# A change to a kernel

A Trainium2 kernel in Tile. Each change is traced through the code before it is run; then its result is given, and at the end why.

## The inputs

From the reference program:

~~~python
D_MODEL = 1024
BATCH = 1
SEQ = 256
DEPTH = 1
GRID_W = 64
CTX_LEN = 256
HEAD_DIM = 64
A_HEADS = 8
A_KV_HEADS = 2
A_GROUP = A_HEADS // A_KV_HEADS
A_WIDTH = A_HEADS * HEAD_DIM
B_HEADS = 4
B_V_DIM = 2 * HEAD_DIM
B_WIDTH = B_HEADS * B_V_DIM
N_BRANCH = 2
A_Q_COLS = A_HEADS * HEAD_DIM
A_KV_COLS = A_KV_HEADS * HEAD_DIM
B_QK_COLS = B_HEADS * 2 * HEAD_DIM
IN_SPLIT = [A_Q_COLS, A_KV_COLS, A_KV_COLS, B_QK_COLS, B_QK_COLS, B_WIDTH, D_MODEL, D_MODEL]
IN_COLS = sum(IN_SPLIT)
IN_OFFSETS = [int(v) for v in np.cumsum(IN_SPLIT)[:-1]]
ROPE_THETA = 10000.0
AXIS_PAIRS = HEAD_DIM // 4
Q_BLOCK = 128
N_EXPERTS = 32
TOP_K = 4
D_EXPERT = D_MODEL
SWIGLU_LIMIT = 7.0
SWIGLU_ALPHA = 1.702
MOE_BLOCK = 128
N_MOD = 6
EPS = 1e-6
SUBLN_EPS = 1e-5
N_HEADS_SB = 8
N_HEADS_FOX = 8
N_HEADS_MOBA = 8
BRANCH_WIDTH = 8 * HEAD_DIM
N_BRANCH_2 = 3
D_FF = 4 * D_MODEL
MOBA_BLOCK = 256
MOBA_TOPK = 3
MOBA_Q_CHUNK = 32
RMS_EPS = 1e-6
NEG_INF = -1e30
FORGET_BIAS_INIT = 2.0
def setup_inputs(seed=0):
    out = dict(first_inputs(seed))
    for name, value in second_inputs(seed + 1).items():
        if name != "x":
            out[name + "_2"] = value
    return out
def setup_inputs(seed=0):
    import zlib
    import numpy as np
    out = dict(_drawn_inputs(seed))
    spreads = {}
    factors = {'norm_attn': 4.557,
     'q_norm_a': 8.0,
     'k_norm_a': 8.0,
     'q_norm_b': 6.902,
     'k_norm_b': 7.443,
     'lambda_q1': 4.374,
     'lambda_q2': 181.104,
     'lambda_k2': 4.676,
     'subln_b': 3.871,
     'router_b': 3.994,
     'b_gate': 8.0,
     'b_up': 8.0,
     'b_down': 8.0,
     'norm_mix_2': 4.473,
     'norm_mlp_2': 9.299,
     'norm_final_2': 19.997}
    for name, (base, spread) in spreads.items():
        noise = np.random.default_rng([zlib.crc32(name.encode()), seed]).standard_normal(out[name].shape)
        drawn = base * np.exp(spread * noise) if base else spread * noise
        out[name] = __import__('jax').numpy.asarray(drawn.astype(out[name].dtype))
    for name, factor in factors.items():
        out[name] = (out[name] * factor).astype(out[name].dtype)
    return out
~~~

## The kernel

This version passes the check below. Parts that the changes do not touch are left out, as marked.

~~~python
from contextlib import ExitStack
import numpy as np
import concourse.bass as bass
import concourse.tile as tile
from concourse import mybir
F32 = mybir.dt.float32
F32R = mybir.dt.float32r
BF = mybir.dt.bfloat16
I32 = mybir.dt.int32
U32 = mybir.dt.uint32
AF = mybir.ActivationFunctionType
OP = mybir.AluOpType
AX = mybir.AxisListType
PSUM = bass.MemoryType.PSUM
D = 1024
T = 256
NE = 32
CAP = 64
NPAIR = NE // 2
SLOTS = 12
EXTRA = 3
def host_constants():
# ... lines 23 to 39 left out
    moe = np.concatenate([iota, eid, base], axis=1)
    after = (p[:, None] > p[None, :]).astype(np.float32)
# ... lines 42 to 51 left out
    return {
        "k_ident": ident,
        "k_rope": np.ascontiguousarray(rope, dtype=np.float32),
        "k_moe": np.ascontiguousarray(moe, dtype=np.float32),
# ... lines 56 to 64 left out
def build(tc, I, out, dbg=None, stop=None):
# ... lines 66 to 68 left out
    def pool(name, bufs=1, st=None, **kw):
        return (st or es).enter_context(tc.tile_pool(name=name, bufs=bufs, **kw))
# ... lines 71 to 74 left out
    def dump(key, ap):
        if dbg and key in dbg:
            nc.sync.dma_start(out=dbg[key], in_=ap)
# ... lines 78 to 81 left out
    small = pool("small", bufs=4)
    whp = pool("whp", bufs=3)
    ring = pool("ring", bufs=SLOTS)
    psp = pool("psp", bufs=8, space=PSUM)
    def bank(which="a", dt=F32, shape=(128, 512)):
        return psp.tile(list(shape), dt, name="bank_" + which, tag="bank")
# ... lines 88 to 93 left out
    def add(key, src, view=None):
        def load(t):
            nc.sync.dma_start(out=t[:, :].rearrange("p (k n) -> p k n", n=src.shape[2]), in_=src)
        specs.append((key, load))
    def add_cols(key, w, c0, ada=(0, 0)):
        src = feat(w, c0, 512)
        for h in range(2):
            add((key, h), src[:, 4 * h:4 * h + 4])
            add_ada(ada[h])
            ada_after[(key, h)] = ada[h]
    def add_rows(key, w, r0):
        src = w[r0:r0 + 512].rearrange("(k p) n -> p k n", p=128)
        for h in range(2):
            add((key, h), src[:, 2 * h:2 * h + 2])
    ada_src = [sl["w_ada"][:, 2048 * g:2048 * g + 2048].rearrange("(k p) n -> p k n", p=128) for g in range(3)]
    ada_todo = [(g, k) for g in (1, 2) for k in range(8)]
    def add_ada(n):
        for _ in range(n):
# ... lines 112 to 114 left out
    def add_oab(key, c0):
# ... lines 116 to 122 left out
        specs.append(((key, 0), load))
        add((key, 1), ob[:, c0:c0 + 512].rearrange("(i p) n -> p i n", p=128))
# ... lines 125 to 152 left out
    for p in range(NPAIR + 1):
        if p < NPAIR:
            add_exp("gate", p, 0)
            add_exp("up", p, 0)
        if p > 0:
            add_exp("down", p - 1, 0)
            add_exp("down", p - 1, 1)
        if p < NPAIR:
            add_exp("gate", p, 1)
            add_exp("up", p, 1)
    for n, c0 in (("a", 0), ("b", 1536), ("c", 3080)):
        add_cols(("k2", n), sl["w_in_2"], c0 + 512)
# ... lines 165 to 182 left out
    def fill():
        while len(live) < room[0] and nxt[0] < len(specs):
            key, load = specs[nxt[0]]
            nxt[0] += 1
            src = ring
            if extra and len(in_extra) < EXTRA and key[0] in ("gate", "up", "down"):
                src = extra[0]
                in_extra.add(key)
            live[key] = src.tile([128, 2048], F32, name="w", tag="w")
            load(live[key])
    def free(key):
        live.pop(key)
        in_extra.discard(key)
# ... lines 196 to 199 left out
    def big(name):
        return ring.tile([128, 2048], F32, name=name, tag="w")
    def big3(name, a):
        return big(name).rearrange("p (a b) -> p a b", a=a)
    dense_keys = ["qa", "kva", "kb", "qb", "vb"] + [("g1", c) for c in range(4)] + [("oab", 0), ("oab", 1), ("wo", 0), ("wo", 1)]
    n1 = 4 * len(dense_keys)
    for n in "abc":
        dense_keys += [("k2", n), ("q2", n), ("v2", n)]
# ... lines 208 to 215 left out
    quarters = []
    half_order = [("qa", 0), ("kva", 0), ("qa", 1), ("kva", 1)]
    for key, hq in half_order + [(key, h) for key in dense_keys[2:] for h in range(2)]:
        for q in (2 * hq, 2 * hq + 1):
            if key == "kva":
                quarters.append(((key, 0), q * 512, 512, q == 3))
            else:
                quarters.append(((key, q // 2), (q % 2) * 1024, 1024, q % 2 == 1))
    split = {}
    nsplit = [0]
    limit = [n1]
    def ensure_split(upto):
        while nsplit[0] < min(upto, limit[0]):
            i = nsplit[0]
            key, o, n, last = quarters[i]
            if key not in live:
                break
            t = live[key]
            wh = whp.tile([128, 1024], F32, name="wh", tag="wh")
            S.activation(r32(wh[:, :n]), t[:, o:o + n], AF.Copy)
            wl = whp.tile([128, 1024], F32, name="wl", tag="wl")
            V.tensor_tensor(r32(wl[:, :n]), t[:, o:o + n], wh[:, :n], op=OP.subtract)
            split[i] = (wh[:, :n], wl[:, :n])
            nsplit[0] += 1
            if last:
                free(key)
    qi = [0]
    bg = []
    def pump(n=1):
        for _ in range(n):
            if bg:
                bg.pop(0)()
    def flush():
        while bg:
            bg.pop(0)()
    def next_quarter(key):
        i = qi[0]
        assert quarters[i][0][0] == key
        ensure_split(i + 3)
        return split.pop(i)
    ada_step = []
    def done_quarter():
        key = quarters[qi[0]][0]
        last = quarters[qi[0]][3]
        qi[0] += 1
        if last:
            for _ in range(ada_after.get(key, 0)):
                ada_step[0]()
    def mm3(o, sh, sl_, mh, ml, first, last):
        PE.matmul(o, r32(sh), r32(mh), start=first, stop=False)
        PE.matmul(o, r32(sh), r32(ml), start=False, stop=False)
        PE.matmul(o, r32(sl_), r32(mh), start=False, stop=last)
    def dense_tok(key, stats, ps, n, steps=1, qs=range(4), packed=False):
        for q in qs:
            wh, wl = next_quarter(key)
            wh = wh.rearrange("p (k n) -> p k n", n=n)
            wl = wl.rearrange("p (k n) -> p k n", n=n)
            kq = wh.shape[1]
            for ti, (hi, lo) in enumerate(stats):
                for k in range(kq):
                    j = q * kq + k
                    mm3(ps[ti], hi(j), lo(j), wh[:, k], wl[:, k], j == 0 and not (packed and ti % 2),
# ... lines 278 to 285 stand in the diff
            for m in range(4):
                for k in range(2):
                    j = 2 * q + k
                    o = ps[m // 2][:, m % 2]
                    c = slice(128 * m, 128 * m + 128)
                    PE.matmul(o, r32(wh[:, k, c]), r32(hi[:, j]), start=j == 0 and m % 2 == 0, stop=False)
                    PE.matmul(o, r32(wh[:, k, c]), r32(lo[:, j]), start=False, stop=False)
                    PE.matmul(o, r32(wl[:, k, c]), r32(hi[:, j]), start=False, stop=j == 7 and m % 2 == 1)
            done_quarter()
            pump(steps)
    def rsqrt(ss, n, scale, eps, out=None):
        dims = [128] + list(n if isinstance(n, tuple) else (n,))
        def tl(nm, dt=F32):
            return small.tile(dims, dt, name=nm, tag=f"{nm}{len(dims)}")
        m, i, y, t = tl("rs_m"), tl("rs_i", I32), tl("rs_y"), tl("rs_t")
        V.tensor_scalar(out=m, in0=ss, scalar1=scale, scalar2=eps, op0=OP.mult, op1=OP.add)
        V.tensor_scalar(out=i, in0=m.bitcast(I32), scalar1=1, scalar2=None, op0=OP.logical_shift_right)
        V.tensor_scalar(out=y.bitcast(I32), in0=i, scalar1=-1.0, scalar2=float(0x5F3759DF), op0=OP.mult, op1=OP.add)
        V.tensor_scalar(out=m, in0=m, scalar1=-0.5, scalar2=None, op0=OP.mult)
        if n == 2:
            o = out if out is not None else y
            for k in range(3):
                for c in range(2):
                    c = slice(c, c + 1)
                    V.scalar_tensor_tensor(out=t[:, c], in0=y[:, c], scalar=y[:, c], in1=m[:, c], op0=OP.mult,
                                           op1=OP.mult)
                for c in range(2):
                    c = slice(c, c + 1)
                    V.scalar_tensor_tensor(out=(o if k == 2 else y)[:, c], in0=t[:, c], scalar=1.5, in1=y[:, c],
                                           op0=OP.add, op1=OP.mult)
            return o
        for _ in range(3):
            V.tensor_tensor(t, y, y, op=OP.mult)
            V.tensor_tensor(t, t, m, op=OP.mult)
            V.scalar_tensor_tensor(out=y, in0=t, scalar=1.5, in1=y, op0=OP.add, op1=OP.mult)
        return y
    x_sb = keep.tile([128, 2, D], F32, name="x_sb")
    ident = keep.tile([128, 128], F32, name="ident")
    ones = keep.tile([128, 128], F32, name="ones")
    cols = keep.tile([128, 96], F32, name="cols")
    mod = keep.tile([128, 3, 4, 4, 2], F32, name="mod")
    gm_b = keep.tile([128, D], F32, name="gm_b")
    kc = keep.tile([128, 256], F32, name="kc")
    iota, eid, ebase = kc[:, 0:64], kc[:, 64:160], kc[:, 160:256]
    kh = keep.tile([128, 512], BF, name="kh")
# ... lines 331 to 335 left out
    def part_sq(parts, tt, h, src):
        junk = whp.tile([128, 1024], F32, name="junk", tag="wh")
        S.activation(junk[:, :src.shape[1]], src, AF.Square, accum_out=parts[:, tt, h:h + 1])
    def new_parts():
        return small.tile([128, 2, 2], F32, name="parts", tag="parts")
    def part_rstd(parts, out=None):
        ss = small.tile([128, 2], F32, name="ss", tag="ss")
        V.tensor_tensor(ss, parts[:, :, 0], parts[:, :, 1], op=OP.add)
# ... lines 344 to 348 left out
    def feat_split(g, gcol, hi, lo):
        ps = bank("a", shape=(128, 2, T))
        transposed(ps, 2 * g, x_sb)
        for j in (2 * g, 2 * g + 1):
            aj = gcol[:, j:j + 1]
            S.activation(r32(hi[:, j]), ps[:, j % 2], AF.Copy, scale=aj)
            V.scalar_tensor_tensor(out=r32(lo[:, j]), in0=ps[:, j % 2], scalar=aj, in1=hi[:, j],
                                   op0=OP.mult, op1=OP.subtract)
    def row_rstd(src):
        ss = small.tile([128, 2], F32, name="ss", tag="ss")
        for tt in range(2):
# ... lines 360 to 362 left out
    def feat_norm(xn, a, b, hi, lo, tmp_pool, groups, eng):
        for g in groups:
            ps = bank("a", shape=(128, 2, T))
            transposed(ps, 2 * g, xn)
            for j in (2 * g, 2 * g + 1):
                tmp = tmp_pool.tile([128, T], F32, name="fn_t", tag="fn_t")
                last = S.activation(r32(hi[:, j]), ps[:, j % 2], AF.Identity, bias=b[:, j:j + 1],
# ... lines 370 to 372 left out
                eng.tensor_tensor(r32(lo[:, j]), tmp, hi[:, j], op=OP.subtract)
# ... lines 374 to 379 left out
    def split_out(hi, lo, src, scale=None):
        if scale is None:
            S.activation(r32(hi), src, AF.Copy)
            V.tensor_tensor(r32(lo), src, hi, op=OP.subtract)
        else:
            S.activation(r32(hi), src, AF.Copy, scale=scale)
            V.scalar_tensor_tensor(out=r32(lo), in0=src, scalar=scale, in1=hi, op0=OP.mult, op1=OP.subtract)
    def body():
        S.preload_act_table_set("exp_and_others")
        ph = phase()
        p1 = pool("p1", st=ph)
        pp = pool("pp", bufs=2, st=ph)
        hi_t = p1.tile([128, 8, T], F32, name="hi_t")
        lo_t = p1.tile([128, 8, T], F32, name="lo_t")
        rwa = p1.tile([128, 8, 32], F32, name="rwa")
        rbr = p1.tile([1, 32], F32, name="rbr")
        xc = big3("xc", 2)
        rows = p1.tile([96, 128], F32, name="rows")
        nc.sync.dma_start(out=x_sb, in_=sl["x"].rearrange("(t p) d -> p t d", p=128))
# ... lines 399 to 414 left out
        ps = bank("b")
        PE.transpose(ps[:, :96], rows, ident[:96, :96])
        V.tensor_copy(cols, ps[:, :96])
# ... lines 418 to 420 left out
        S.activation(sg, cols[:, 0:16], AF.Exp, scale=-1.0)
        V.tensor_scalar(out=sg, in0=sg, scalar1=1.0, scalar2=None, op0=OP.add)
        V.reciprocal(sg, sg)
        for r in range(2):
            V.tensor_tensor(ada_s[:, :, r], cols[:, 8 * r:8 * r + 8], sg[:, 8 * r:8 * r + 8], op=OP.mult)
        xn = big3("xn", 2)
        rx = row_rstd(x_sb)
        for tt in range(2):
            G.tensor_scalar(out=xn[:, tt], in0=x_sb[:, tt], scalar1=rx[:, tt:tt + 1], scalar2=1.0,
# ... lines 430 to 444 left out
        def ada_first(s):
# ... lines 446 to 462 left out
            for f in range(2):
                b0 = 48 + 8 * f + 4 * s
                V.tensor_tensor(mod0[:, f, 4 * s:4 * s + 4].rearrange("p (q i) r -> p q i r", q=2), v[:, f, :, :, 0:2],
                                cols[:, b0:b0 + 4].rearrange("p (q i) -> p q i", q=2).unsqueeze(3)
                                .to_broadcast([128, 2, 2, 2]), op=OP.add)
            js = slice(4 * s, 4 * s + 4)
            for r in range(2):
                V.scalar_tensor_tensor(out=ab[:, 2 * r, js], in0=mod0[:, 1, js, r], scalar=1.0,
                                       in1=cols[:, 16 + 4 * s:20 + 4 * s], op0=OP.add, op1=OP.mult)
                V.tensor_copy(ab[:, 2 * r + 1, js], mod0[:, 0, js, r])
        def ada_one():
# ... lines 474 to 489 left out
            bias = cols[:, 48 + 16 * g:64 + 16 * g].rearrange("p (c i) -> p i c", c=4)
# ... lines 491 to 510 left out
        chi = big3("chi", 8)
        clo = big3("clo", 8)
        set_room(6)
        last = feat_norm(xn, ab[:, 0], ab[:, 1], hi_t, lo_t, small, (0, 1), V)
        with tc.issue_after(last.ins):
            rc = row_rstd(xc)
        for tt in range(2):
            G.tensor_scalar(out=xc[:, tt], in0=xc[:, tt], scalar1=rc[:, tt:tt + 1], scalar2=1.0,
                            op0=OP.mult, op1=OP.mult)
        def stat(hi, lo, tt):
            s = slice(128 * tt, 128 * tt + 128)
            return (lambda j: hi[:, j, s], lambda j: lo[:, j, s])
        tiles4 = [stat(hi_t, lo_t, 0), stat(hi_t, lo_t, 1), stat(chi, clo, 0), stat(chi, clo, 1)]
        tiles2 = tiles4[:2]
        kva = big("kva")
        va = kva[:, 0:512].rearrange("p (k n) -> p k n", k=4)
        ka_t = kva[:, 512:1024]
        vb = big3("vb", 4)
        kb_t = big3("kb_t", 4)
        qq = big("qq").rearrange("p (w i t) -> p w i t", w=2, i=4)
# ... lines 531 to 537 left out
        def rope_apply(src, nh, k, tt, dst, vw=None, pd=None):
# ... lines 539 to 623 left out
        ya = big("ya").rearrange("p (w i t) -> p w i t", w=2, i=4)
# ... lines 625 to 678 left out
        def attend_b():
            units = [(h, qt) for h in range(4) for qt in range(2)]
            st = {}
            def score(u, m):
# ... lines 683 to 687 left out
                if m == 0:
                    st[u] = (pr, rl)
                else:
                    p0, r0 = st[u]
                    G.tensor_scalar(out=pr, in0=pr, scalar1=rl, scalar2=nlam, op0=OP.mult, op1=OP.mult)
                    V.scalar_tensor_tensor(out=p0, in0=p0, scalar=r0, in1=pr, op0=OP.mult, op1=OP.add)
                    st[u] = p0
            def trans(u):
                h, qt = units[u]
                pr = st.pop(u)
# ... lines 698 to 702 left out
                st[u] = at_
            def pv(u):
                h, qt = units[u]
                at_ = st.pop(u)
# ... lines 707 to 722 left out
            def fin1():
                yb_sb = late["sb"]
                late["yb"] = big("yb").rearrange("p (w i t) -> p w i t", w=2, i=4)
# ... lines 726 to 744 left out
        psq = [bank("a") for _ in range(2)]
        dense_tok("qa", tiles2, psq, 512, qs=(0, 1))
        feat_norm(xc, ab[:, 2], ab[:, 3], chi, clo, small, (0, 1), G)
        pk = [bank("a") for _ in range(2)]
        ps = [pk[ti // 2][:, 256 * (ti % 2):256 * (ti % 2) + 256] for ti in range(4)]
        dense_tok("kva", tiles4, ps, 256, qs=(0, 1), packed=True)
        ada_first(1)
        feat_norm(xn, ab[:, 0], ab[:, 1], hi_t, lo_t, small, (2, 3), V)
        dense_tok("qa", tiles2, psq, 512, qs=(2, 3))
# ... lines 754 to 757 left out
        bg.extend(f[2:])
        dense_tok("kva", tiles4, ps, 256, qs=(2, 3), packed=True)
        flush()
        for tt in range(4):
# ... lines 762 to 765 left out
        bg.extend(f[4:])
        ps = [bank("a") for _ in range(4)]
# ... lines 768 to 772 left out
        bg.extend(f[4:])
        ps = [bank("a") for _ in range(2)]
# ... lines 775 to 779 left out
        bg.extend(f[2:])
        ps = [bank("a") for _ in range(4)]
        dense_tok("vb", tiles4, ps, 512)
        flush()
        for tt in range(4):
# ... lines 785 to 811 left out
        for nm in ("b_gate", "b_up"):
            o = b3[nm]
            t = big("bt")
# ... lines 815 to 824 left out
        tg = [big3(f"tg{k}", 8) for k in range(2)]
        bg.extend(attend_a())
        bg.extend(attend_b())
        for c in range(4):
            ps = [bank("a", shape=(128, 2, T)) for _ in range(2)]
            dense_feat(("g1", c), hi_t, lo_t, ps, steps=3)
# ... lines 831 to 842 left out
        for h in range(2):
            pso = [bank("a", shape=(128, 2, T)) for _ in range(2)]
            psq = [bank("b", shape=(128, 2, T)) for _ in range(2)]
            key = ("oab", h)
            for q in range(4):
                wh, wl = next_quarter(key)
# ... lines 849 to 861 left out
            for b in range(2):
                j = 4 * h + 2 * b
                m1 = pp.tile([128, 2, T], F32, name="m1", tag="pexp")
                m2 = pp.tile([128, 2, T], F32, name="m2", tag="pexp1")
                V.scalar_tensor_tensor(out=m1, in0=tg[0][:, j:j + 2], scalar=1.0, in1=pso[b], op0=OP.add, op1=OP.mult)
                V.scalar_tensor_tensor(out=m2, in0=tg[1][:, j:j + 2], scalar=1.0, in1=psq[b], op0=OP.add, op1=OP.mult)
                V.tensor_tensor(m1, m1, m2, op=OP.add)
                split_out(hi_t[:, j:j + 2], lo_t[:, j:j + 2], m1, 0.5)
        V.scalar_tensor_tensor(out=v42(abm[:, 0]), in0=mod_vec(4, 0), scalar=1.0, in1=v42(cols[:, 24:32]),
                               op0=OP.add, op1=OP.mult)
        V.tensor_copy(v42(abm[:, 1]), mod_vec(3, 0))
        V.tensor_tensor(rwa, rw, abm[:, 0].unsqueeze(2).to_broadcast([128, 8, 32]), op=OP.mult)
        shb = whp.tile([128, 8, 128], F32, name="shb", tag="wl")
        V.tensor_copy(shb, abm[:, 1].unsqueeze(2).to_broadcast([128, 8, 128]))
        ps = bank("b", shape=(128, 32))
        PE.matmul(ps, ones[0:1, :], rbr, start=True, stop=False)
        for j in range(8):
            PE.matmul(ps, shb[:, j], rw[:, j], start=False, stop=j == 7)
        V.tensor_copy(rbb, ps)
        parts = new_parts()
        pl = bank("b", shape=(128, 2, 32))
        def router(h):
            xt = whp.tile([128, 4, T], F32, name="xt", tag="wh")
            def t(b):
                def run():
                    ps = bank("b", shape=(128, 2, T))
                    transposed(ps, 4 * h + 2 * b, x_sb)
                    (V.tensor_copy if b else S.copy)(xt[:, 2 * b:2 * b + 2], ps)
                return run
            def m():
                for k in range(4):
                    j = 4 * h + k
                    for tt in range(2):
                        PE.matmul(pl[:, tt], xt[:, k, 128 * tt:128 * tt + 128], rwa[:, j],
                                  start=j == 0 and tt == 0, stop=j == 7 and tt == 1)
            return [t(0), t(1), m]
        for h in range(2):
            ps = [bank("a") for _ in range(2)]
            dense_tok(("wo", h), tiles2, ps, 512)
            for tt in range(2):
                s = slice(512 * h, 512 * h + 512)
                m1 = pp.tile([128, 512], F32, name="m1", tag="pexp")
                V.tensor_tensor(m1, ps[tt], ga_b[:, s], op=OP.mult)
                V.tensor_tensor(x_sb[:, tt, s], x_sb[:, tt, s], m1, op=OP.add)
                part_sq(parts, tt, h, x_sb[:, tt, s])
            bg.extend(router(h))
        flush()
        dump("x1", x_sb)
# ... lines 910 to 919 stand in the diff
        m2 = pool("m2", bufs=2, st=ph)
        extra.append(pool("more", bufs=EXTRA, st=ph))
        set_room(SLOTS + EXTRA)
        rr = m1.tile([128, 2], F32, name="rr")
        part_rstd(parts, rr)
        lg = m1.tile([128, 2, 32], F32, name="lg")
        for tt in range(2):
            V.scalar_tensor_tensor(out=lg[:, tt], in0=pl[:, tt], scalar=rr[:, tt:tt + 1], in1=rbb,
                                   op0=OP.mult, op1=OP.add)
        mx = m1.tile([128, 2, 8], F32, name="tmx")
        ix = m1.tile([128, 2, 8], U32, name="tix")
        xf = m1.tile([128, 2, 8], F32, name="txf")
        pr = m1.tile([128, 2, 4], F32, name="tpr")
        sm = m1.tile([128, 2, 2], F32, name="tsm")
        eq = m2.tile([128, 2, 4, 32], F32, name="teq", tag="sc")
        wt = m1.tile([128, 2, 32], F32, name="wt")
        for tt in range(2):
            V.max(out=mx[:, tt], in_=lg[:, tt])
        V.tensor_tensor(pr, mx[:, :, 0:4], mx[:, :, 0:1].to_broadcast([128, 2, 4]), op=OP.subtract)
        S.activation(pr, pr, AF.Exp)
        for tt in range(2):
            V.max_index(out=ix[:, tt], in_max=mx[:, tt], in_values=lg[:, tt])
        V.tensor_copy(xf, ix)
        V.tensor_tensor(eq, iota[:, :32].unsqueeze(1).unsqueeze(1).to_broadcast([128, 2, 4, 32]),
                        xf[:, :, 0:4].unsqueeze(3).to_broadcast([128, 2, 4, 32]), op=OP.is_equal)
        sel_b = m1.tile([128, 2, 32], BF, name="sel_b")
        with nc.allow_low_precision(reason="at most one of the four is 1, the others are 0"):
            V.tensor_reduce(out=sel_b, in_=eq.rearrange("p t k e -> p t e k"), axis=AX.X, op=OP.add)
        pp_ = bank("b", shape=(128, 2, 32))
        PE.matmul(pp_[:, 0], strict_b, sel_b[:, 0], start=True, stop=True)
        PE.matmul(pp_[:, 1], ones_b, sel_b[:, 0], start=True, stop=False)
        PE.matmul(pp_[:, 1], strict_b, sel_b[:, 1], start=False, stop=True)
        pos = m1.tile([128, 2, 32], F32, name="pos")
        V.scalar_tensor_tensor(out=pos, in0=pp_, scalar=1.0, in1=sel_b, op0=OP.add, op1=OP.mult)
        V.tensor_scalar(out=pos, in0=pos, scalar1=-1.0, scalar2=None, op0=OP.add)
        def token_weights():
            V.tensor_reduce(out=sm[:, :, 0], in_=pr, axis=AX.X, op=OP.add)
            V.reciprocal(sm[:, :, 1], sm[:, :, 0])
            V.tensor_tensor(pr, pr, sm[:, :, 1:2].to_broadcast([128, 2, 4]), op=OP.mult)
            V.tensor_tensor(eq, eq, pr.unsqueeze(3).to_broadcast([128, 2, 4, 32]), op=OP.mult)
            V.tensor_reduce(out=wt, in_=eq.rearrange("p t k e -> p t e k"), axis=AX.X, op=OP.add)
            dump("wt", wt)
            t = m1.tile([128, 2, 32], F32, name="w3t")
            V.tensor_copy(w3[:, :, 0], wt)
            V.tensor_tensor(t, wt, w3[:, :, 0], op=OP.subtract)
# ... lines 965 to 978 left out
        def prep2(p):
# ... lines 980 to 982 left out
            for g in range(8 // n):
                ps = bank("a", shape=(128, n, 2 * CAP))
                for k in range(n):
                    j = n * g + k
                    for tt in range(2):
                        PE.matmul(ps[:, k], x_sb[:, tt, 128 * j:128 * j + 128],
# ... lines 989 to 1035 left out
        acc = [[bank("b") for _ in range(2)] for _ in range(2)]
# ... lines 1037 to 1048 left out
        for tt in range(2):
# ... lines 1050 to 1053 left out
        def expert_mm(nm, p, h, lhs, bias):
            ps = bank("a")
            if bias is not None:
                PE.matmul(ps, sel3[:, 2 * p:2 * p + 2].rearrange("p e s -> p (e s)"),
                          b3[bias][:, 512 * h:512 * h + 512], start=True, stop=False)
            for jh in range(2):
                w = [live[(nm, p, h, jh, ab)].rearrange("p (j n) -> p j n", j=4) for ab in range(2)]
                for jj in range(4):
                    j = 4 * jh + jj
                    for ab in range(2):
                        PE.matmul(ps[64 * ab:64 * ab + 64], lhs(j, ab), w[ab][:, jj],
                                  start=bias is None and j == 0, stop=j == 7)
                for ab in range(2):
                    free((nm, p, h, jh, ab))
            return ps
        def xg_of(p):
            xg = pairs[p]["xg"]
            return lambda j, ab: xg[:, j, 64 * ab:64 * ab + 64]
        def gate(p, h):
            ps = expert_mm("gate", p, h, xg_of(p), "b_gate")
            gs = whp.tile([128, 1024], F32, name="gs", tag="wh")
            g_, s_ = gs[:, 0:512], gs[:, 512:1024]
            V.tensor_scalar(out=g_, in0=ps, scalar1=7.0, scalar2=None, op0=OP.min)
            S.activation(s_, g_, AF.Sigmoid, scale=1.702)
            V.tensor_tensor(g_, g_, s_, op=OP.mult)
            state["g", p, h] = g_
        def up(p, h):
            ps = expert_mm("up", p, h, xg_of(p), "b_up")
            u_ = m2.tile([128, 512], F32, name="e2", tag="e2")
            V.tensor_scalar(out=u_, in0=ps, scalar1=7.0, scalar2=-7.0, op0=OP.min, op1=OP.max)
            V.scalar_tensor_tensor(out=u_, in0=u_, scalar=1.0, in1=state.pop(("g", p, h)), op0=OP.add, op1=OP.mult)
            state["a", p, h] = u_
        def trans(p, h):
            a = state.pop(("a", p, h))
            if h == 0:
                state["at", p] = m2.tile([128, 8, 128], F32, name="at", tag="at")
            ps = bank("a", shape=(128, 4, 128))
            for i in range(4):
                PE.transpose(ps[:, i], a[:, 128 * i:128 * i + 128], ident)
            S.copy(state["at", p][:, 4 * h:4 * h + 4], ps)
        def down(p, h):
            at_ = state["at", p]
            ps = expert_mm("down", p, h, lambda j, ab: at_[:, j, 64 * ab:64 * ab + 64], None)
            ws = pairs[p]["ws"]
            y = whp.tile([128, 1024], F32, name="y", tag="wl")
# ... lines 1099 to 1107 stand in the diff
                    PE.matmul(acc[tt][h], st_, r32(yh), start=False, stop=False)
                    PE.matmul(acc[tt][h], st_, r32(yl), start=False, stop=p == NPAIR - 1)
        it = m1.tile([128, 1], F32, name="it")
        G.memset(it, 0.0)
        def overflow():
            nv = nc.values_load(nov[0:1, 0:1], min_val=0, max_val=16)
            with tc.For_i(0, nv, 1):
                oh = m1.tile([128, 96], F32, name="oh")
                eb = m1.tile([128, 8], F32, name="eb")
                V.scalar_tensor_tensor(out=oh, in0=oidx, scalar=it, in1=ov, op0=OP.is_equal, op1=OP.mult)
                jk = m1.tile([128, 96], F32, name="jk")
                V.scalar_tensor_tensor(out=jk, in0=oh, scalar=1.0, in1=eid, op0=OP.mult, op1=OP.mult,
                                       accum_out=eb[:, 0:1])
                V.scalar_tensor_tensor(out=jk, in0=oh, scalar=1.0, in1=ebase, op0=OP.mult, op1=OP.mult,
                                       accum_out=eb[:, 1:2])
                V.tensor_scalar(out=it, in0=it, scalar1=1.0, scalar2=None, op0=OP.add)
                ei = m1.tile([1, 1], I32, name="ei")
                V.tensor_copy(ei, eb[0:1, 0:1])
                ev = nc.sync.value_load(ei[0:1, 0:1], min_val=0, max_val=NE - 1)
                one = m1.tile([128, 32], F32, name="one")
                V.tensor_scalar(out=one, in0=iota[:, :32], scalar1=eb[:, 0:1], scalar2=None, op0=OP.is_equal)
                jk2 = m1.tile([128, 32], F32, name="jk2")
                for tt in range(2):
                    V.scalar_tensor_tensor(out=jk2, in0=one, scalar=1.0, in1=pos[:, tt], op0=OP.mult, op1=OP.mult,
                                           accum_out=eb[:, 2 + tt:3 + tt])
                    V.scalar_tensor_tensor(out=jk2, in0=one, scalar=1.0, in1=wt[:, tt], op0=OP.mult, op1=OP.mult,
                                           accum_out=eb[:, 4 + tt:5 + tt])
                    V.tensor_scalar(out=eb[:, 2 + tt:3 + tt], in0=eb[:, 2 + tt:3 + tt], scalar1=eb[:, 1:2], scalar2=None,
                                    op0=OP.subtract)
                gr = m2.tile([128, 2, CAP], F32, name="gr", tag="gr")
                gw = m2.tile([128, 2, CAP], F32, name="gw", tag="gb")
                for tt in range(2):
                    V.tensor_scalar(out=gr[:, tt], in0=iota, scalar1=eb[:, 2 + tt:3 + tt],
                                    scalar2=rr[:, tt:tt + 1], op0=OP.is_equal, op1=OP.mult)
                    V.tensor_scalar(out=gw[:, tt], in0=iota, scalar1=eb[:, 2 + tt:3 + tt],
                                    scalar2=eb[:, 4 + tt:5 + tt], op0=OP.is_equal, op1=OP.mult)
                ps = bank("a", shape=(128, 8, CAP))
                for j in range(8):
                    for tt in range(2):
                        PE.matmul(ps[:, j], x_sb[:, tt, 128 * j:128 * j + 128], gr[:, tt], start=tt == 0, stop=tt == 1)
                xo = m2.tile([128, 8, CAP], F32, name="xo", tag="xg")
                V.tensor_tensor(xo, ps, abm[:, 0].unsqueeze(2).to_broadcast([128, 8, CAP]), op=OP.mult)
                V.tensor_tensor(xo, xo, abm[:, 1].unsqueeze(2).to_broadcast([128, 8, CAP]), op=OP.add)
                sw = m2.tile([64, T], F32, name="sw", tag="gr")
                ps = bank("a", shape=(64, T))
# ... lines 1153 to 1162 left out
                            j = 2 * q + k
                            PE.matmul(ps, lhs(j), w[:, k], start=j == 0, stop=j == 7)
                    return ps
                def block_bias(nm, h):
                    t = whp.tile([64, 512], F32, name="bb", tag="wl")
                    nc.sync.dma_start(out=t, in_=sl[nm][bass.ds(ev, 1), 512 * h:512 * h + 512].to_broadcast([64, 512]))
                    return t
                ato = m2.tile([128, 8, CAP], F32, name="ato", tag="at")
                for h in range(2):
                    ps = block_mm("gate", lambda j: xo[:, j], h)
                    bt = block_bias("b_gate", h)
                    g_ = m2.tile([64, 512], F32, name="e2", tag="e2")
                    V.tensor_tensor(g_, ps, bt, op=OP.add)
                    V.tensor_scalar(out=g_, in0=g_, scalar1=7.0, scalar2=None, op0=OP.min)
                    s_ = whp.tile([64, 512], F32, name="s_", tag="wl")
                    S.activation(s_, g_, AF.Sigmoid, scale=1.702)
                    V.tensor_tensor(g_, g_, s_, op=OP.mult)
                    ps = block_mm("up", lambda j: xo[:, j], h)
                    bt = block_bias("b_up", h)
                    u_ = whp.tile([64, 512], F32, name="u_", tag="wl")
                    V.tensor_tensor(u_, ps, bt, op=OP.add)
                    V.tensor_scalar(out=u_, in0=u_, scalar1=7.0, scalar2=-7.0, op0=OP.min, op1=OP.max)
                    V.scalar_tensor_tensor(out=u_, in0=u_, scalar=1.0, in1=g_, op0=OP.add, op1=OP.mult)
                    ps = bank("a", shape=(128, 4, CAP))
                    for i in range(4):
                        PE.transpose(ps[:, i], u_[:, 128 * i:128 * i + 128], ident[:64, :64])
                    V.tensor_copy(ato[:, 4 * h:4 * h + 4], ps)
                for h in range(2):
                    s = slice(512 * h, 512 * h + 512)
                    ps = block_mm("down", lambda j: ato[:, j], h)
                    y_ = whp.tile([64, 512], F32, name="y_", tag="wl")
                    V.tensor_copy(y_, ps)
                    for tt in range(2):
                        PE.matmul(acc[tt][h], sw[:, 128 * tt:128 * tt + 128], y_, start=False, stop=False)
        overflow()
        for p in range(NPAIR + 1):
            if p == NPAIR:
                set_room(5)
            if p < NPAIR:
                gate(p, 0)
            if p > 0:
                trans(p - 1, 1)
            if p < NPAIR:
                up(p, 0)
            if p == 0:
# ... lines 1208 to 1214 stand in the diff
                trans(p, 0)
# ... lines 1216 to 1222 stand in the diff
                    prep2(p + 1)
# ... lines 1224 to 1244 stand in the diff
        nc.scalar.dma_start(out=km, in_=I["k_mix"])
        mask_b, rel_b = km[:, 0:384], km[:, 384:768]
        slope_b = km[:, 768:1792].rearrange("p (h n) -> p h n", h=8)
        pick_b = km[:, 1792:2816].rearrange("p (h n) -> p h n", h=8)
        fw = q1.tile([128, 8, 8], F32, name="fw")
        nc.scalar.dma_start(out=fw, in_=feat(sl["w_in_2"], 3072, 8))
        bf_ = q1.tile([8, 1], F32, name="bf_")
# ... lines 1252 to 1263 stand in the diff
        def spread():
            rd = q1.tile([128, 2, 128], F32, name="rd")
            V.tensor_copy(rd, r2.unsqueeze(2).to_broadcast([128, 2, 128]))
            ps = bank("b", shape=(128, T))
# ... lines 1268 to 1286 stand in the diff
            dense_feat(("q2", n), hi_t, lo_t, ps)
            for b in range(2):
                V.scalar_tensor_tensor(out=qt[:, 2 * b:2 * b + 2], in0=ps[b], scalar=0.125, in1=rbc2,
                                       op0=OP.mult, op1=OP.mult)
            ps = [bank("a") for _ in range(2)]
            dense_tok(("v2", n), tiles2, ps, 512)
            for tt in range(2):
                S.activation(vt[:, tt], ps[tt], AF.Copy, scale=r2[:, tt:tt + 1])
            kqv[n] = (kt, qt, vt)
        outs = {}
        def out_tiles(n):
            o = big("oh").rearrange("p (w i t) -> p w i t", w=2, i=4)
            outs[n] = (o[:, 0], o[:, 1])
        def pv_pair(n, i, w0, w1):
            kt, qt, vt = kqv[n]
            if i == 0:
                out_tiles(n)
            ps = bank("b", shape=(128, T))
            for e, w in ((0, w0), (1, w1)):
                c = slice(64 * (2 * i + e), 64 * (2 * i + e) + 64)
                PE.matmul(ps[64 * e:64 * e + 64, :], vt[:, 0, c], w[:, 0:256], start=True, stop=False)
            for e, w in ((0, w0), (1, w1)):
                c = slice(64 * (2 * i + e), 64 * (2 * i + e) + 64)
                PE.matmul(ps[64 * e:64 * e + 64, 128:256], vt[:, 1, c], w[:, 256:384], start=False, stop=True)
            split_out(outs[n][0][:, i], outs[n][1][:, i], ps)
        def stick():
            n = "a"
            zs, sps, ws = {}, {}, {}
            kt, qt, vt = kqv[n]
            def s0(h):
                i = h // 2
                z = bank("b", shape=(128, 384))
                r = slice(64 * (h % 2), 64 * (h % 2) + 64)
                PE.matmul(z[:, 0:256], kt[r, i, 0:128], qt[r, i], start=True, stop=False)
                PE.matmul(z[:, 256:384], kt[r, i, 128:256], qt[r, i, 128:256], start=False, stop=True)
                a = q2.tile([128, 384], F32, name="sa", tag="sa")
                sp = q3.tile([128, 384], F32, name="sp", tag="sp")
                S.activation(a, z, AF.Abs)
                with tc.issue_after(pre.ins):
                    S.activation(a, a, AF.Exp, scale=-1.0)
                    last_ln[0] = S.activation(a, a, AF.Ln, bias=1.0)
                V.scalar_tensor_tensor(out=sp, in0=z, scalar=0.0, in1=a, op0=OP.max, op1=OP.add)
                V.scalar_tensor_tensor(out=a, in0=z, scalar=0.0, in1=a, op0=OP.min, op1=OP.subtract)
                d = sp.rearrange("p (a b) -> p a b", b=128)[:, 0:3:2]
                G.affine_select(out=d, in_=d, pattern=[[0, 2], [1, 128]], compare_op=OP.is_gt, fill=0.0, base=0,
                                channel_multiplier=-1)
# ... lines 1333 to 1356 left out
        cb = q1.tile([128, T], BF, name="cb")
        def forget_gate():
# ... lines 1359 to 1361 left out
            f = q1.tile([8, T], F32, name="f_")
            a = q1.tile([8, T], F32, name="fa")
# ... lines 1364 to 1371 left out
            c = q1.tile([8, T], F32, name="fc")
# ... lines 1373 to 1376 left out
            for k in range(3):
                V.tensor_copy(cb[32 * k:32 * k + 8], c)
                if k < 2:
                    t = q1.tile([8, T], BF, name=f"fb{k}")
                    V.tensor_copy(t, c)
                    V.tensor_tensor(c, c, t, op=OP.subtract)
        hsum = big3("hsum", 8)
# ... lines 1384 to 1429 left out
        def gates(n):
            t = big3("tg", 8)
            for h in range(2):
                ps = [bank("a", shape=(128, 2, T)) for _ in range(2)]
                dense_feat(("g2", n, h), hi_t, lo_t, ps)
# ... lines 1435 to 1440 left out
        def lift(n, t):
            hi, lo = outs["abc"[n]]
            dump("o2" + "abc"[n], hi)
            ps = [bank("a", shape=(128, 2, T)) for _ in range(4)]
            for q in range(4):
                wh, wl = next_quarter(("br", n))
                for m in range(8):
                    o = ps[m // 2][:, m % 2]
                    c = slice(128 * m, 128 * m + 128)
                    PE.matmul(o, r32(wh[:, c]), r32(hi[:, q]), start=q == 0 and m % 2 == 0, stop=False)
                    PE.matmul(o, r32(wh[:, c]), r32(lo[:, q]), start=False, stop=False)
                    PE.matmul(o, r32(wl[:, c]), r32(hi[:, q]), start=False, stop=q == 3 and m % 2 == 1)
                done_quarter()
                pump()
            if n == 0:
                mix.append(big3("mixed", 8))
# ... lines 1457 to 1466 left out
        G.tensor_tensor(hsum, hi_t, lo_t, op=OP.add)
        forget_gate()
        bg.extend(stick())
        project("b")
        flush()
        bg.extend(soft("b"))
# ... lines 1473 to 1476 left out
        bg.extend(soft("c"))
# ... lines 1478 to 1483 left out
        mhi, mlo = big3("mhi", 8), big3("mlo", 8)
# ... lines 1485 to 1489 left out
        parts = new_parts()
        for h in range(2):
            ps = [bank("a") for _ in range(2)]
            dense_tok(("wo2", h), stats, ps, 512)
            for tt in range(2):
                s = slice(512 * h, 512 * h + 512)
                V.tensor_tensor(x_sb[:, tt, s], x_sb[:, tt, s], ps[tt], op=OP.add)
                part_sq(parts, tt, h, x_sb[:, tt, s])
            bg.extend([lambda: None] + [lambda g=2 * h + b: feat_split(g, cols[:, 40:48], hi_t, lo_t) for b in range(2)])
        flush()
        dump("x3", x_sb)
        at("x3")
        set_room(8)
        r = part_rstd(parts)
        rq = q1.tile([128, 2], F32, name="rq")
        V.tensor_tensor(rq, r, r, op=OP.mult)
        acc = [[bank("b") for _ in range(2)] for _ in range(2)]
        hid = {}
        def ff_up(c):
            ps = [bank("a", shape=(128, 2, T)) for _ in range(2)]
            dense_feat(("fu", c), hi_t, lo_t, ps)
            hb = big("hh").rearrange("p (w i t) -> p w i t", w=2, i=4)
# ... lines 1512 to 1531 left out
        nf = big("nf")[:, :D]
# ... lines 1533 to 1538 left out
        parts = new_parts()
        for tt in range(2):
            for h in range(2):
                s = slice(512 * h, 512 * h + 512)
                V.scalar_tensor_tensor(out=x_sb[:, tt, s], in0=acc[tt][h], scalar=rq[:, tt:tt + 1], in1=x_sb[:, tt, s],
                                       op0=OP.mult, op1=OP.add)
                part_sq(parts, tt, h, x_sb[:, tt, s])
        r = part_rstd(parts)
        for tt in range(2):
            V.scalar_tensor_tensor(out=x_sb[:, tt], in0=x_sb[:, tt], scalar=r[:, tt:tt + 1], in1=nf,
                                   op0=OP.mult, op1=OP.mult)
            nc.sync.dma_start(out=out[0, 128 * tt:128 * tt + 128, :], in_=x_sb[:, tt])
        ph.close()
    if True:
        with es:
            try:
                body()
            except Stop:
                for st in reversed(phases):
                    st.close()
# ... lines 1559 to 1577 left out
~~~

## The check

Each version is built for the chip and then run in the instruction-level simulator with its race detector on. The run must end, and the outputs must be finite and agree with the reference within bounds. A version can fail by a data race, a semaphore race, a deadlock, NaN or inf, wrong values, a read of memory that it has not written, or a refusal by the build. The simulator fills memory that was never written with NaN and refuses most reads of bytes that still belong to an earlier tile. Tile gives a tile its slot at its first write; tiles of one tag take their slots in the order in which the code first writes them, while other ready work may be reordered; a deadlock over slots is found when the kernel is built.

## Change 1, to the kernel above

~~~diff
--- before.py
+++ after.py
@@ -278,8 +278,8 @@
                         j == 7 and (not packed or ti % 2 == 1))
             done_quarter()
             pump(steps)
-    def dense_feat(key, hi, lo, ps, steps=1):
-        for q in range(4):
+    def dense_feat(key, hi, lo, ps, steps=1, qs=range(4)):
+        for q in qs:
             wh, wl = next_quarter(key)
             wh = wh.rearrange("p (k n) -> p k n", n=512)
             wl = wl.rearrange("p (k n) -> p k n", n=512)
@@ -910,10 +910,10 @@
         at("x1")
         set_room(12)
         ph.close()
-        moe(pl, parts)
+        begun = moe(pl, parts)
         dump("x2", x_sb)
         at("x2")
-        block2()
+        block2(*begun)
     def moe(pl, parts):
         ph = phase()
         m1 = pool("m1", st=ph)
@@ -1099,9 +1099,9 @@
             yh, yl = y[:, 0:512], y[:, 512:1024]
             split_out(yh, yl, ps, ws)
             state["y", p, h] = (yh, yl)
-        def scatter(p):
+        def scatter(p, hs=(0, 1)):
             sc = pairs[p]["sc"]
-            for h in range(2):
+            for h in hs:
                 yh, yl = state.pop(("y", p, h))
                 for tt in range(2):
                     st_ = r32(sc[:, 128 * tt:128 * tt + 128])
@@ -1208,7 +1208,7 @@
                 prep3(0)
             if p == NPAIR - 1:
                 down_bias()
-            if p > 0:
+            if 0 < p < NPAIR:
                 down(p - 1, 0)
                 down(p - 1, 1)
             if p < NPAIR:
@@ -1216,7 +1216,7 @@
                 if p + 1 < NPAIR:
                     prep1(p + 1)
                 gate(p, 1)
-            if p > 0:
+            if 0 < p < NPAIR:
                 scatter(p - 1)
             if p < NPAIR:
                 if p + 1 < NPAIR:
@@ -1224,21 +1224,33 @@
                 up(p, 1)
                 if p + 1 < NPAIR:
                     prep3(p + 1)
+        hi, lo = big3("hi", 8), big3("lo", 8)
+        parts = new_parts()
+        ps_k = None
+        limit[0] = len(quarters)
         for h in range(2):
+            down(NPAIR - 1, h)
+            if h:
+                ps_k = [bank("a", shape=(128, 2, T)) for _ in range(2)]
+                dense_feat(("k2", "a"), hi, lo, ps_k, qs=(0, 1))
+            scatter(NPAIR - 1, (h,))
             for tt in range(2):
                 s = slice(512 * h, 512 * h + 512)
                 t = m2.tile([128, 512], F32, name="e2", tag="e2")
                 V.tensor_tensor(t, acc[tt][h], gm_b[:, s], op=OP.mult)
                 V.tensor_tensor(x_sb[:, tt, s], x_sb[:, tt, s], t, op=OP.add)
+            for g in (2 * h, 2 * h + 1):
+                feat_split(g, cols[:, 32:40], hi, lo)
+            for tt in range(2):
+                part_sq(parts, tt, h, x_sb[:, tt, 512 * h:512 * h + 512])
         ph.close()
-    def block2():
+        return hi, lo, parts, ps_k
+    def block2(hi_t, lo_t, parts, ps_k):
         ph = phase()
+        kvp = pool("kvp", bufs=2, st=ph)
         q1 = pool("q1", st=ph)
         q2 = pool("q2", bufs=2, st=ph)
         q3 = pool("q3", bufs=3, st=ph)
-        limit[0] = len(quarters)
-        hi_t = q1.tile([128, 8, T], F32, name="hi_t")
-        lo_t = q1.tile([128, 8, T], F32, name="lo_t")
         after = q1.tile([128, 128], F32, name="after")
         nc.scalar.dma_start(out=after, in_=I["k_after"])
         km = q1.tile([128, 2816], BF, name="km")
@@ -1252,12 +1264,6 @@
         nc.scalar.dma_start(out=bf_, in_=I["b_forget_2"].rearrange("o e -> e o"))
         pre = tc.keep_in_program_order(S.preload_act_table_set("natural_log_exp_and_others"))
         last_ln = [None]
-        for g in range(4):
-            feat_split(g, cols[:, 32:40], hi_t, lo_t)
-        parts = new_parts()
-        for h in range(2):
-            for tt in range(2):
-                part_sq(parts, tt, h, x_sb[:, tt, 512 * h:512 * h + 512])
         r2 = q1.tile([128, 2], F32, name="r2")
         part_rstd(parts, r2)
         rbc = q1.tile([128, T], F32, name="rbc")
@@ -1268,19 +1274,23 @@
             for tt in range(2):
                 PE.matmul(ps[:, 128 * tt:128 * tt + 128], rd[:, tt], ident, start=tt == 0, stop=tt == 1)
             S.copy(rbc, ps)
-        bg.extend([lambda: None, lambda: None, spread])
+        bg.extend([lambda: None, spread])
         rbc2 = rbc.unsqueeze(1).to_broadcast([128, 2, T])
         dump("h2", hi_t)
         tiles2 = [(lambda j, s=slice(128 * tt, 128 * tt + 128): hi_t[:, j, s],
                    lambda j, s=slice(128 * tt, 128 * tt + 128): lo_t[:, j, s]) for tt in range(2)]
         kqv = {}
         def project(n):
-            kv = big("kv")
+            kv = kvp.tile([128, 2048], F32, name="kv", tag="kv")
             kt = kv[:, :1024].rearrange("p (i t) -> p i t", i=4)
             vt = kv[:, 1024:].rearrange("p (a n) -> p a n", a=2)
             qt = q2.tile([128, 4, T], F32, name="qt", tag="qt")
-            ps = [bank("a", shape=(128, 2, T)) for _ in range(2)]
-            dense_feat(("k2", n), hi_t, lo_t, ps)
+            if n == "a":
+                ps = ps_k
+                dense_feat(("k2", n), hi_t, lo_t, ps, qs=(2, 3))
+            else:
+                ps = [bank("a", shape=(128, 2, T)) for _ in range(2)]
+                dense_feat(("k2", n), hi_t, lo_t, ps)
             for b in range(2):
                 V.tensor_tensor(kt[:, 2 * b:2 * b + 2], ps[b], rbc2, op=OP.mult)
             ps = [bank("a", shape=(128, 2, T)) for _ in range(2)]
~~~

### Trace

1. The diff, hunk by hunk.
   - `dense_feat` gains `qs`, selecting which quarters to run.
   - `begun = moe(...)` and `block2(*begun)` carry `hi, lo, parts, ps_k` across.
   - `scatter` gains `hs`.
   - Both `if p > 0` become `0 < p < NPAIR`, so trip 16 no longer runs `down` or `scatter`.
   - The tail of `moe` takes `hi`, `lo` from the ring (tag "w"), runs down/scatter per half, starts k2 "a" quarters 0 and 1 into two banks, and does `feat_split` and `part_sq`.
   - `block2` loses the q1 tiles `hi_t`, `lo_t` and gains `kvp` (2 slots); `kv` leaves the ring.
   - `bg` loses one no-op before `spread`.
   - `project("a")` runs quarters 2 and 3 only.

2. Is an expert step lost or doubled? Trip 1 runs `down(0, ·)` and `scatter(0)`. Trip 15 runs `down(14, ·)` and `scatter(14)`. Trip 16 runs `set_room(5)` and `trans(15, 1)` only. The tail then runs `down(15, 0)`, `scatter(15, (0,))`, `down(15, 1)`, `scatter(15, (1,))`. `state["y", p, h]` is written by `down` and popped once per half. `down(15, 0)` reads all 8 slices of `state["at", 15]`: `trans(15, 0)` ran in trip 15 and `trans(15, 1)` in trip 16. Every pair is scattered exactly once.

3. Is `acc[tt][0]` complete when it is read at h = 0? The last matmul of pair 15 into it carries `stop=p == NPAIR - 1` and is emitted by `scatter(15, (0,))`, ahead of `V.tensor_tensor(t, acc[tt][h], gm_b[:, s], ...)`. `acc[tt][1]` is another bank, so its still open group is untouched. The read is of the complete sum.

4. Do the early k2 quarters read only written parts of `hi`, `lo`? At h = 0, `g` is 0 and 1, so j = 0..3 is written, from columns 0..511 of `x_sb`, which that same pass has just updated. Quarters 0 and 1 use `j = 2 * q + k` = 0..3. At h = 1, `g` is 2 and 3, giving j = 4..7, and `project("a")` reads those in quarters 2 and 3. The halves match.

5. The quarter bookkeeping. `limit[0] = len(quarters)` precedes the first `next_quarter`. Quarter n1 asks for splits up to n1+3, the next up to n1+4; all four belong to k2 "a" halves 0 and 1. With room 15 before `set_room(5)`, if every free refills, live holds 8 down tiles and 7 later ones, the two k2 tiles among them. After the two downs live is 7, then 5 once both k2 halves are split, so no load is issued there. `bg` was flushed before `moe`, and no printed `moe` line adds to it, so the pump is empty.

6. Can whp deadlock? In "wl" the order is y(15,0), y(15,1), then wl of quarters 0, 1, 2, 3, with 3 slots. y(15,0) goes after its scatter; y(15,1) is held until `scatter(15, (1,))`, emitted after the quarters. With y(15,1), q0 and q1 resident, q2 waits for q0's matmuls, which need only `hi[:, 0:2]` and `lo[:, 0:2]`; q3 waits for q1's or for the scatter. In "wh", q0, q1, q2 fill three slots, q3 follows q0, and the `part_sq` junk of h = 1 follows q1. Quarters 2 and 3 remain held into `block2`, leaving one slot that recycles. `ensure_split` in `project("a")` then needs that third slot for quarter 4. Every wait points at work that does not need the waiter.

7. Ring slots at the tail, worst case. If no down tile of pair 15 sits in `extra`, the order is 8 downs, 7 later weights, `hi`, `lo`: 17 tiles for 12 slots. After `down(15, 0)`, 4 downs + 7 weights + `hi` = 12, and `lo` waits. Who frees a slot? `down(15, 1)`, which comes later in the code. Does it depend on `lo`? Its matmuls read `at_` and weights and need a bank. Bank order is g = 0, g = 1, then that bank: 4 acc + 2 + 1 = 7 of 8, even if the split banks stay held for `lo`. So it can run, being ready work, and its four frees let `lo` in. No cycle.

8. PSUM during h = 1: acc[·][1] takes 2, down's bank 1, `ps_k` 2, two feature banks at most: 7, with acc[·][0] released. `ps_k` has `start` only at j = 0 with even m, so `first_mm` clears the bank's bits once, and the odd m overwrites through cleared bits on its own columns. The Trainium skill says these bits stay with physical PSUM until the next `first_mm` there; `ps_k` stays allocated until `project("a")` reads it, so nobody else clears them. Quarters 2 and 3 accumulate.

9. Is `rbc` written before `project("a")` multiplies by it? Only two quarters now pump: quarter 2 pops the no-op, quarter 3 pops `spread`. `S.copy(rbc, ps)` is therefore emitted before `V.tensor_tensor(kt..., ps[b], rbc2)`. With two no-ops left in place, `spread` would have come too late; the diff removes exactly one. `spread` reads `r2`, written by `part_rstd(parts, r2)` from `parts` with all four entries filled in `moe`.

10. `kvp` with 2 slots for three `kv` tiles. "a" and "b" take the slots; "c" needs "a" released. `bg.extend(stick())`, `project("b")`, `flush()` emit the stick readers of "a" before `soft("b")`. The `project("c")` call is in left-out lines, but the printed order puts `soft("c")` after these. No reader of "a" shows after the flush.

11. Space: q1 gives up 2 × 8192 bytes per partition and `kvp` takes 2 × 8192. Equal.

12. Ring load through `block2`: `hi`, `lo` now occupy two slots to the end, while `kv` leaves. Around the lifts: `hi`, `lo`, three `oh`, one `tg`, `mixed` and 5 live weights make 12. For the feed-forward, `set_room(8)` plus `hi`, `lo` and two `hh` make 12; `nf` comes on top of these. Loops and any room settings in between are left out, so these totals are not fully closed.

13. New names: in `moe`, `parts` is rebound after `part_rstd(parts, rr)` used the old value; `hi`, `lo` enter `block2` as `hi_t`, `lo_t`, the names that later code uses. Operand kinds are those of the removed lines.

14. Weighing: no printed line gives a race, an unwritten read or a wrong sum. The riskiest new access is the write of `lo` waiting on a slot that later code frees, closed by `down(15, 1)` needing neither `hi` nor `lo`, with 7 of 8 banks in use. The residual risk is a slot deadlock in the unseen parts of `block2`. The forecast is a pass.

Verdict before the run: it passes the check (chance of passing: 80 in 100).

### Result

The version passed the check.

## Why change 1 passed

A near version read memory that it had not written, or went out of bounds:

~~~text
RuntimeError: Attempt to read data for sbuf tensor rbc_7316 (id: 1089) accessed memory that's potentially conflicting with
  - at_7016 (line 1089, 
~~~

From that version to this one:

~~~diff
--- before.py
+++ after.py
@@ -1275,5 +1275,5 @@
                 PE.matmul(ps[:, 128 * tt:128 * tt + 128], rd[:, tt], ident, start=tt == 0, stop=tt == 1)
             S.copy(rbc, ps)
-        bg.extend([lambda: None, lambda: None, spread])
+        bg.extend([lambda: None, spread])
         rbc2 = rbc.unsqueeze(1).to_broadcast([128, 2, T])
         dump("h2", hi_t)
~~~

The easiest place to break was the broadcast `rbc`. `project("a")` now runs `dense_feat(("k2", n), hi_t, lo_t, ps, qs=(2, 3))`, and each quarter pops one entry of `bg` through `pump(steps)` with `steps=1`. Two pops happen before `V.tensor_tensor(kt[:, 2 * b:2 * b + 2], ps[b], rbc2, op=OP.mult)`. With `bg.extend([lambda: None, spread])` the second pop runs `spread`, whose `S.copy(rbc, ps)` is the writer, so Tile sees write then read and orders them.

The near version differs only in that line: `[lambda: None, lambda: None, spread]`. Its two pops take both no-ops, and the multiply is emitted before anything has written `rbc`. Its message says a read of `rbc_7316` met memory conflicting with `at_7016`. The `at` tile comes from pool `m2`, closed when `moe` ends, so its bytes are likely the ones `q1` reused for `rbc`.

The old kernel kept two no-ops safely because its k2 "a" pass ran four quarters and reached `spread` on the third. The deciding order can be read from the code, with the message as evidence: Tile tracks dependencies as the instructions are emitted, so a write emitted after its reader cannot feed it.

The trace in hindsight. The forecast was right. Step 9 decided it: it counted two pumps, placed `spread` on the second, and said that with two no-ops `spread` would come too late, which the near run shows. Recounts hold: 8 + 7 + 2 = 17 ring tiles, 4 + 7 + 1 = 12 slots, 4 + 2 + 1 and 2 + 1 + 2 + 2 = 7 banks, and 2 × 8192 bytes on each side. Steps 10 and 12 rested partly on left-out lines, namely the `project("c")` call and the feed-forward loops. The passing build settles the slot doubts of steps 6, 7, 10 and 12 for this schedule; it says nothing about the chip, where this version is not run.

To carry over. When part of a loop that pumps deferred work is moved earlier, recount the pops left before the first read of each deferred result, and check that its writer is emitted within them.
